# A change to a kernel

A Trainium2 kernel in raw Bass. Each change is traced through the code before it is run; then its result is given, and at the end why.

## The inputs

From the reference program:

~~~python
D_MODEL = 1024
BATCH = 1
SEQ = 2048
DEPTH = 1
CHUNK = 64
Q_BLOCK = 128
D_MIX = D_MODEL
D_ATTN = D_MIX // 2
D_RWKV = D_MIX - D_ATTN
DH_A = 64
DV_A = 2 * DH_A
H_A = D_ATTN // DV_A
ROT_DIM = DH_A // 4
ROPE_THETA = 500000.0
QK_NORM_EPS = 1e-6
SUBLN_EPS = 1e-5
RWKV_HEAD = 64
H_R = D_RWKV // RWKV_HEAD
DECAY_LORA = 64
AAA_LORA = 64
GATE_LORA = 128
LN_X_EPS = 64e-5
RWKV_COLS = 3 * D_RWKV + DECAY_LORA + AAA_LORA + GATE_LORA
D_IN = 3 * D_ATTN + RWKV_COLS
N_GROUPS = 4
EXPERTS_PER_GROUP = 8
N_EXPERTS = N_GROUPS * EXPERTS_PER_GROUP
TOP_K = 2
D_EXPERT = 512
MOE_BLOCK = 128
NORM_EPS = 1e-6
kernel_name = 'hymba_diffattn_rwkv7_hmoe_block'
_drawn_inputs = setup_inputs
def setup_inputs(seed: int = 0) -> dict:
    key = jax.random.key(seed)
    ks = iter(jax.random.split(key, 32))
    f32 = jnp.float32
    L = DEPTH
    nrm = lambda shape, sc: jax.random.normal(next(ks), shape, f32) * sc
    uni = lambda shape, lo, hi: jax.random.uniform(next(ks), shape, f32, lo, hi)
    return {
        'x': nrm((BATCH, SEQ, D_MODEL), 1.0),
        'ln1_g': 1.0 + nrm((L, D_MODEL), 0.02),
        'w_in': nrm((L, D_MODEL, D_IN), D_MODEL ** -0.5),
        'q_norm_g': 1.0 + nrm((L, DH_A), 0.02),
        'k_norm_g': 1.0 + nrm((L, DH_A), 0.02),
        'lambda_q1': nrm((L, DH_A), 0.1),
        'lambda_k1': nrm((L, DH_A), 0.1),
        'lambda_q2': nrm((L, DH_A), 0.1),
        'lambda_k2': nrm((L, DH_A), 0.1),
        'subln_g': 1.0 + nrm((L, DV_A), 0.02),
        'shift_mu': uni((L, RWKV_COLS), 0.0, 1.0),
        'w0': uni((L, D_RWKV), -6.5, -1.5),
        'w_lora_up': nrm((L, DECAY_LORA, D_RWKV), 0.1),
        'a0': nrm((L, D_RWKV), 0.1),
        'a_lora_up': nrm((L, AAA_LORA, D_RWKV), AAA_LORA ** -0.5),
        'g_lora_up': nrm((L, GATE_LORA, D_RWKV), GATE_LORA ** -0.5),
        'k_k': 0.85 + nrm((L, D_RWKV), 0.02),
        'k_a': 1.0 + nrm((L, D_RWKV), 0.02),
        'r_k': nrm((L, D_RWKV), 0.1),
        'ln_x_g': 1.0 + nrm((L, D_RWKV), 0.02),
        'ln_x_b': nrm((L, D_RWKV), 0.02),
        'w_out': nrm((L, D_MIX, D_MODEL), D_MIX ** -0.5),
        'ln2_g': 1.0 + nrm((L, D_MODEL), 0.02),
        'w_router_group': nrm((L, D_MODEL, N_GROUPS), D_MODEL ** -0.5),
        'b_router_group': nrm((L, N_GROUPS), 0.01),
        'w_router_expert': nrm((L, D_MODEL, N_EXPERTS), D_MODEL ** -0.5),
        'b_router_expert': nrm((L, N_EXPERTS), 0.01),
        'w_exp_gate': nrm((L, N_EXPERTS, D_MODEL, D_EXPERT), D_MODEL ** -0.5),
        'w_exp_up': nrm((L, N_EXPERTS, D_MODEL, D_EXPERT), D_MODEL ** -0.5),
        'w_exp_down': nrm((L, N_EXPERTS, D_EXPERT, D_MODEL), D_EXPERT ** -0.5),
    }
def setup_inputs(seed=0):
    import zlib
    import numpy as np
    out = dict(_drawn_inputs(seed))
    spreads = {}
    factors = {'k_norm_g': 8.992,
     'lambda_q1': 64.0,
     'w_lora_up': 2.739,
     'a0': 2.672,
     'k_k': 10.58,
     'k_a': 3.524,
     'ln_x_g': 9.498,
     'ln_x_b': 3.942,
     'b_router_group': 18.569,
     'b_router_expert': 13.527,
     'q_norm_g': 2.687,
     'lambda_k2': 3.045,
     'subln_g': 4.393,
     'ln2_g': 3.472}
    for name, (base, spread) in spreads.items():
        noise = np.random.default_rng([zlib.crc32(name.encode()), seed]).standard_normal(out[name].shape)
        drawn = base * np.exp(spread * noise) if base else spread * noise
        out[name] = __import__('jax').numpy.asarray(drawn.astype(out[name].dtype))
    for name, factor in factors.items():
        out[name] = (out[name] * factor).astype(out[name].dtype)
    return out
~~~

## The kernel

This version passes the check below. Parts that the changes do not touch are left out, as marked.

~~~python
from contextlib import ExitStack
import concourse.bass as bass
from concourse import mybir
import numpy as np
F32 = mybir.dt.float32
I32 = mybir.dt.int32
U32 = mybir.dt.uint32
ACT = mybir.ActivationFunctionType
ALU = mybir.AluOpType
AX = mybir.AxisListType.X
P = 128
D = 1024
S = 2048
KC = D // P
GT = 256
NG = S // GT
NT = S // P
DA = 512
# ... lines 19 to 21 left out
NPAIR = 4
C = 64
NCH = S // C
CPG = GT // C
ROW = 5 * C + 1
# ... lines 27 to 30 left out
BT = 64
NB = 2 * S // BT + 2 * NE
# ... lines 33 to 40 left out
class Pool:
    def __init__(self, nc, ctx, tag):
        self.nc, self.ctx, self.tag = nc, ctx, tag
    def sb(self, name, shape, dt=F32):
        return self.ctx.enter_context(self.nc.sbuf_tensor(f"{self.tag}_{name}", shape, dt))
    def ps(self, name, shape, dt=F32):
        return self.ctx.enter_context(self.nc.psum_tensor(f"{self.tag}_{name}", shape, dt))
    def sem(self, name):
        return self.ctx.enter_context(self.nc.semaphore(f"{self.tag}_{name}"))
class Count:
    def __init__(self, sem, turn, per):
        self.sem, self.turn, self.per, self.n = sem, turn, per, 0
# ... lines 53 to 64 left out
def middle(ap, n):
    return ap.unsqueeze(1).broadcast_to([ap.shape[0], n, ap.shape[1]])
# ... lines 67 to 70 left out
NM = len(MAIN)
AUX_A = {j: [] for j in range(NM)}
AUX_D = {j: [] for j in range(NM)}
TURNS = {j: [] for j in range(NM)}
# ... lines 75 to 87 left out
XT = GT // P
def project(nc, io, dr):
    with ExitStack() as ctx:
# ... lines 91 to 119 left out
        st = m.sb("st", [P, CPG, ROW])
# ... lines 121 to 132 left out
        s_first = m.sem("first")
# ... lines 134 to 141 left out
        s_xs = m.sem("xs")
# ... lines 143 to 159 left out
        s_apart = m.sem("apart")
# ... lines 161 to 164 left out
        s_act = m.sem("act")
        s_dve = m.sem("dve")
        o_st, o_bon, o_g, o_q, o_v = (m.sem(n) for n in ("o_st", "o_bon", "o_g", "o_q", "o_v"))
        block = ctx.enter_context(nc.Block())
# ... lines 169 to 231 left out
        def _(pool):
            with pool.Fori(0, NG) as g:
                pool.wait_ge(s_cs, 16 * g + 16)
                for p in range(8):
                    pool.wait_ge(s_qn, 8 * g + p + 3)
                    pool.wait_ge(s_qo, 8 * g + p + 1)
                    pool.tensor_tensor(m1[:, p % 2, :], qn[:, p % 2, :], cosin[:, 0, :], ALU.mult).then_inc(s_m1, 1)
        @block.tensor
        def _(pe):
# ... lines 241 to 249 left out
            def group(g, half):
                pe.wait_ge(s_xnT, XT * g + XT + 1)
                na = nd = 0
                for j, (kind, i) in enumerate(MAIN):
# ... lines 254 to 259 left out
                    for k in range(KC):
                        if kind == "v":
                            out, lhs, rhs = big[j % 2][:, 0:DA], xnT[:, half, k, i * P:(i + 1) * P], w_in[:, k, 2 * DA:3 * DA]
                        else:
                            c0 = 3 * DA + i * P if kind == "mix" else i * P
                            out, lhs, rhs = big[j % 2][:, 0:GT], w_in[:, k, c0:c0 + P], xnT[:, half, k, :]
# ... lines 266 to 269 left out
                    for what, p in AUX_A[j]:
# ... lines 271 to 273 left out
                        if what == "w":
                            pe.wait_ge(s_tanh, g + 1)
                            lhs, rhs = loras[0:64, 0, cs], lot[0:64, 0, :]
                        elif what == "a":
                            pe.wait_ge(s_mixed, RT * g + 3)
                            lhs, rhs = loras[64:128, 0, cs], lo[64:128, 0, :]
                        elif what == "g":
                            pe.wait_ge(s_sig, g + 1)
                            lhs, rhs = loras[:, 1, cs], lot[:, 1, :]
                        elif what == "kk":
                            pe.wait_ge(s_ksq, 4 * g + p + 1)
                            lhs, rhs = ones2[:, :], ksq[:, :]
                        else:
                            pe.wait_ge(s_evac, NM * g + 15 + p + 3)
                            lhs, rhs = ones2[:, :], qsq[:, p % 2, :]
# ... lines 289 to 301 left out
        def _(act):
# ... lines 303 to 323 left out
            with act.Fori(0, NG) as g:
                ch = Count(s_act, g + 1, XT)
                na = 0
                for j, (kind, i) in enumerate(MAIN):
# ... lines 328 to 357 left out
                    for what, p in AUX_A[j]:
                        act.wait_ge(s_aa, NA * g + na + 1)
                        src = aux_a[na % 2][:, 0:GT]
# ... lines 361 to 376 left out
        def _(dve):
# ... lines 378 to 395 left out
            def group(g, half):
# ... lines 397 to 400 left out
                for j, (kind, i) in enumerate(MAIN):
# ... lines 402 to 405 left out
                    if kind == "mix":
                        u = ubuf[:, j % 2, :]
                        if j < 2:
                            dst = lo[:, j, :]
                        else:
                            dst = krv[:, (j - 2) // 3 % 2, (j - 2) % 3, :]
# ... lines 412 to 425 left out
                    for what, p in AUX_A[j]:
                        ready = NA * g + ORDER_A.index((what, p)) + 3
                        if what == "kk":
# ... lines 429 to 442 left out
                            dve.tensor_copy(st[:, :, 5 * C:5 * C + 1], chunked(dec[:, 0, :])[:, :, C - 1:C]).then_inc(s_prep, 1)
# ... lines 444 to 449 left out
                    for what, p in AUX_D[j]:
                        dve.wait_ge(s_ad, ND * g + nd + 1)
                        src = aux_d[nd % 2][:, 0:GT]
                        nd += 1
                        dve.wait_ge(o_bon, 64 * g + 16 * p + 16)
                        dve.tensor_tensor(bon[:, :], src, krv[:, p % 2, 2, :], ALU.mult).then_inc(s_ad_free, 1)
                    for p in TURNS[j]:
# ... lines 457 to 460 left out
                        dve.sem_inc(s_apart, 1)
# ... lines 462 to 466 left out
                    for what, p in AUX_A[j]:
                        if what == "w":
                            k, r = krv[:, p % 2, 0, :], krv[:, p % 2, 1, :]
                            dve.wait_ge(s_aa_free, NA * g + ORDER_A.index(("a", p)) + 3)
# ... lines 471 to 495 left out
def width(u):
# ... lines 497 to 523 left out
def attend(nc, io, dr, keep):
    with ExitStack() as ctx:
# ... lines 526 to 549 left out
        s_ld = [m.sem(f"ld{x}") for x in range(2)]
# ... lines 551 to 563 left out
        s_dve = m.sem("dve")
        block = ctx.enter_context(nc.Block())
        STEPS = attention_steps()
        def after(eng, sem, n):
            if n > 0:
                eng.wait_ge(sem, n)
        @block.sync
        def _(sp):
            def load(h):
                x = h % 2
                after(sp, s_sc, NU_H * (h - 1))
                sp.dma_start(qT[x][:, :], dr["qk"][h]).then_inc(s_ld[x], 16)
                sp.dma_start(kT[x][:, :], dr["qk"][h + H_A]).then_inc(s_ld[x], 16)
                after(sp, s_pv, NU_H * (h - 1))
                sp.dma_start(vh[x][:, :, :], dr["v"][:, h * P:(h + 1) * P].rearrange("(t p) n -> p t n", p=P))\
                    .then_inc(s_ldv[x], 16)
            for dst, src in ((lams[:, :, :], io["lams"]), (mask[:, :, :], io["c_mask"]), (ident[:, :], io["c_ident"])):
                sp.dma_start(dst, src).then_inc(s_const, 16)
            load(0)
            for h in range(1, H_A):
                load(h)
        @block.tensor
        def _(pe):
            pe.wait_ge(s_const, 48)
            for kind, u in STEPS:
                if kind == "scores":
                    t, s = UNITS[u]
                    h, i, w = t // NT, t % NT, width(u)
                    if u == first_unit(h * NT):
                        pe.wait_ge(s_ld[h % 2], 32 * (h // 2) + 32)
# ... lines 594 to 604 left out
                if kind == "turn":
                    pe.wait_ge(s_pd, u + 1)
                    after(pe, s_pt, u - 1)
                    for b in range(width(u) // P):
# ... lines 609 to 611 left out
                if kind == "values":
# ... lines 613 to 617 left out
                    if s == 0:
                        after(pe, s_o, t - 1)
                    for b in range(width(u) // P):
# ... lines 621 to 624 left out
        @block.scalar
        def _(act):
            act.wait_ge(s_lam, 3)
            act.activation(lam[:, 2:4], lam[:, 0:2], ACT.Exp).then_inc(s_lam, 1)
            for kind, u in STEPS:
                if kind == "soft":
                    (t, s), w = UNITS[u], width(u)
                    act.wait_ge(s_mx, u + 1)
                    after(act, s_pd, u + 1 - RE)
                    for c in range(2):
                        ins = act.activation(e[:, u % RE, c, 0:w], sc[u % 2][:, c, 0:w], ACT.Exp,
                                             bias=nmx[:, t % RE, c, s:s + 1], accum_out=sums[:, t % RE, c, s:s + 1])
                    ins.then_inc(s_exp, 1)
                if kind == "maxima":
                    t = u
                    n = t % NT // 4 + 1
                    act.wait_ge(s_df, t + 1)
                    act.activation(f[:, t % RE, :, 0:n], f[:, t % RE, :, 0:n], ACT.Exp).then_inc(s_f, 1)
                if kind == "turn":
                    w = width(u)
                    act.wait_ge(s_tr, u + 1)
                    after(act, s_pv, u - 1)
                    act.activation(pt[:, u % 2, 0:w], ptp[u % 2][:, 0:w], ACT.Copy).then_inc(s_pt, 1)
        @block.gpsimd
        def _(pool):
            for kind, u in STEPS:
                if kind == "scale":
                    (t, s), w = UNITS[u], width(u)
                    pool.wait_ge(s_cf, t + 1)
                    after(pool, s_pd, u - 1)
                    pool.tensor_scalar(tt[:, u % 2, 0:w], e[:, u % RE, 1, 0:w], cf[:, t % RE, 1, s:s + 1], None,
                                       ALU.mult).then_inc(s_t, 1)
        @block.vector
        def _(dve):
            dve.wait_ge(s_const, 48)
            pairs = lams[:, :, :].rearrange("p (a b) n -> p a b n", b=2)
            dve.tensor_tensor(pairs[:, :, 0, :], pairs[:, :, 0, :], pairs[:, :, 1, :], ALU.mult).then_inc(s_lam, 2)
            dve.wait_ge(s_lam, 2)
            dve.tensor_reduce(lam[:, 0:2], pairs[:, :, 0, :], AX, ALU.add).then_inc(s_lam, 1)
# ... lines 664 to 669 left out
            ch = Count(s_dve, 0, 5 * NT * H_A)
            for kind, u in STEPS:
                if kind == "soft":
                    (t, s), w = UNITS[u], width(u)
# ... lines 674 to 689 left out
                    link(dve, ch, dve.tensor_tensor(rs, rd, sign[:, :], ALU.mult))
                    dve.tensor_tensor(cf[:, r, :, 0:n], f[:, r, :, 0:n], wide(rs, n), ALU.mult).then_inc(s_cf, 1)
                    dve.wait_ge(s_cf, t + 1)
                if kind == "combine":
                    (t, s), w = UNITS[u], width(u)
                    dve.wait_ge(s_t, u + 1)
                    after(dve, s_tr, u - 3)
                    dve.scalar_tensor_tensor(pd[:, u % 4, 0:w], e[:, u % RE, 0, 0:w],
                                             cf[:, t % RE, 0, s:s + 1], tt[:, u % 2, 0:w], ALU.mult, ALU.add)\
                        .then_inc(s_pd, 1)
                if kind == "out":
                    t = u
                    dve.wait_ge(s_pv, last_unit(t) + 1)
# ... lines 703 to 941 stand in the diff
        m = Pool(nc, ctx, "me")
        self.dr, self.blank = dr, io["c_blank"]
        self.before = m.sb("before", [P, P])
        self.ones = m.sb("ones", [P, P])
        self.caps = m.sb("caps", [P, 2, NE])
        self.bnum = m.sb("bnum", [P, 2])
        self.w_out = keep["w_out"]
        self.w_rt = m.sb("w_rt", [P, KC, 4 + NE])
        self.b_rt = m.sb("b_rt", [P, 4 + NE])
        self.cols = keep["cols"]
        self.subln = m.sb("subln", [P, P])
        self.ident = keep["ident"]
        self.mean2 = m.sb("mean2", [P, P])
        self.giota = m.sb("giota", [P, NE])
        self.eiota = m.sb("eiota", [P, NE])
        self.bg = m.sb("bg", [P, 2, 2, NPAIR, GT])
        self.s_const, self.s_wout, self.s_blank = m.sem("const"), m.sem("wout"), m.sem("blank")
        self.s_bg = [m.sem(f"bg_ld{x}") for x in range(2)]
        self.consts = [(self.w_rt[:, :, :], io["w_rt"]),
# ... lines 961 to 963 left out
                       (self.before[:, :], io["c_before"]), (self.ones[:, :], io["c_ones"]),
# ... lines 965 to 967 left out
    def load_bg(self, sp, T):
        for n, src in enumerate((self.dr["bonus"], self.dr["g"])):
            sp.dma_start(self.bg[:, T % 2, n], src[:, :, T * GT:(T + 1) * GT].rearrange("a p n -> p a n"))\
                .then_inc(self.s_bg[T % 2], 16)
    def ahead(self, sp):
        sp.dma_start(self.dr["table"].rearrange("(p n) w -> p (n w)", p=P), self.blank).then_inc(self.s_blank, 16)
        for dst, src in self.consts:
            sp.dma_start(dst, src).then_inc(self.s_const, 16)
# ... lines 976 to 978 left out
class Weights:
    def __init__(self, nc, io, res, ctx):
        m = Pool(nc, ctx, "ew")
        self.io = io
        self.wgu = [res[:, c:c + 2 * KC * DE].rearrange("p (k a n) -> p k a n", k=KC, a=2) for c in (0, 2 * NT * DA)]
        self.wd = [res[:, 2 * KC * DE + x * 4 * D:2 * KC * DE + (x + 1) * 4 * D].rearrange("p (k n) -> p k n", n=D)
                   for x in range(2)]
        self.s_wi = [m.sem(f"wi{x}") for x in range(2)]
        self.s_wo = [m.sem(f"wo{x}") for x in range(2)]
    def gate_up(self, sp, e, x):
        for n, src in enumerate((self.io["w_exp_gate"], self.io["w_exp_up"])):
            sp.dma_start(self.wgu[x][:, :, n, :], src[0, e].rearrange("a (k p) n -> p (a k) n", p=P)).then_inc(self.s_wi[x], 16)
    def down(self, sp, e, x):
        sp.dma_start(self.wd[x], self.io["w_exp_down"][0, e].rearrange("a (k p) n -> p (a k) n", p=P)).then_inc(self.s_wo[x], 16)
def merge(nc, io, dr, keep, early, weights):
    with ExitStack() as ctx:
# ... lines 995 to 999 left out
        before, ones, caps, bnum = early.before, early.ones, early.caps, early.bnum
# ... lines 1001 to 1008 left out
        mix = m.sb("mix", [P, 2, 2 * NPAIR, GT])
# ... lines 1010 to 1012 left out
        st = m.sb("st", [P, 3, XT])
# ... lines 1014 to 1047 left out
        s_init = m.sem("init")
# ... lines 1049 to 1060 left out
        s_apart = m.sem("apart")
# ... lines 1062 to 1069 left out
        block = ctx.enter_context(nc.Block())
# ... lines 1071 to 1080 left out
        def half(i, x, ahead):
            return i + (x + ahead) // 2, (x + ahead) % 2
        @block.sync
        def _(sp):
# ... lines 1085 to 1087 left out
            def turn(i, x, prep, mean, main, late):
# ... lines 1089 to 1100 left out
                for t in range(XT):
                    rows = bass.ds(T * GT + t * P, P)
                    sp.wait_ge(s_h, 2 * T + t + 2)
                    sp.dma_start(io["out"][0, rows, :], hb[:, t, :]).then_inc(o_h[t], 16)
# ... lines 1105 to 1107 left out
                    sp.dma_start(dr["hn"][rows, :], hn[:, t, :]).then_inc(o_hn[t], 16)
# ... lines 1109 to 1118 left out
        def _(pool):
            pool.iota(ids[:, :], [[P, NT]], base=0, channel_multiplier=1).then_inc(s_ids, 1)
            pool.wait_ge(s_ids, 1)
            pool.tensor_scalar(rec[:, :, :, 0], wide(ids[:, :], 2), 0.0, None, ALU.add).then_inc(s_tok, 1)
            pool.wait_ge(s_tok, 1)
            pool.wait_ge(early.s_blank, 16)
            for tile in range(NT):
                pool.wait_ge(s_place, tile + 1)
                for n in range(2):
                    pool.indirect_dma_start(dr["table"], bass.IndirectOffsetOnAxis(slot[:, tile, n:n + 1], 0),
                                            rec[:, tile, n, :], None).then_inc(o_sc, 16)
            pool.wait_ge(o_sc, 16 * 2 * NT)
            pool.wait_ge(s_seat, 1)
            seats = dr["table"].rearrange("(n t) w -> n (t w)", t=BT)
            for n in range(2):
                pool.indirect_dma_start(keep["tb"][:, n, :, :].rearrange("p t w -> p (t w)"), None, seats,
                                        bass.IndirectOffsetOnAxis(keep["seat"][:, n:n + 1], 0)).then_inc(keep["s_tb"][n], 16)
        @block.tensor
        def _(pe):
            def project_tile(i, x, t, between=None):
                T = 2 * i + x
                tok = slice(t * P, (t + 1) * P)
# ... lines 1141 to 1183 left out
            def averages(out_sem, src):
# ... lines 1185 to 1187 left out
            def turn(i, x, prep, mean, main, late):
# ... lines 1189 to 1222 left out
        def _(act):
# ... lines 1224 to 1239 left out
            def turn(i, x, prep, mean, main, late):
# ... lines 1241 to 1276 left out
        def _(dve):
# ... lines 1278 to 1359 left out
            def turn(i, x, prep, mean, main, late):
# ... lines 1361 to 1446 left out
        rows = m.sb("rows", [P, 2 * P], U32)
# ... lines 1448 to 1462 left out
        py = m.ps("py", [P, 512])
# ... lines 1464 to 1484 left out
        s_apart = m.sem("apart")
        s_apart_pe = m.sem("apart_pe")
        block = ctx.enter_context(nc.Block())
        def pairs(eng):
            return eng.value_load(keep["turns"][0:1, 0:1], min_val=NE - 1, max_val=NB // 2 - 1)
# ... lines 1490 to 1496 left out
        def _(sp):
            def refill(i, q):
                n, first = blocks_of(sp, 4 * i + q - 2)
                sp.wait_ge(s_pgu, first + n)
                weights.gate_up(sp, bass.ds(EPG * q + i, 1), q % 2)
                sp.wait_ge(s_py, first + n)
                weights.down(sp, bass.ds(EPG * q + i, 1), q % 2)
            for q in range(2, 4):
                refill(0, q)
            with sp.Fori(1, EPG) as i:
                for q in range(4):
                    refill(i, q)
# ... lines 1509 to 1608 left out
            def turn(i, x, n, first):
                pe.wait_ge(s_wi[1 - x], 32 * (i + x) + 32)
                pe.sem_inc(s_apart_pe, 1)
                body(below(first + n, NB - 1), 1 - x, below(first + n - 1, NB - 1), i, x)
# ... lines 1613 to 1675 left out
            def add(b, x, turn):
                dve.wait_ge(s_py, b + 1)
                dve.wait_ge(s_acc[x], 16 * turn + 16)
                dve.wait_ge(o_y, 16 * b + 16)
                dve.scalar_tensor_tensor(yb[x][:, :], py[:, :], gates[:, bass.ds(b, 1)], acc[x][:, :],
                                         ALU.mult, ALU.add).then_inc(s_yb, 1)
# ... lines 1682 to 1709 left out
    dr = {
        "qk": scratch("qk_s", [8, P, S]), "v": scratch("v_s", [S, DA]),
        "chunks": scratch("chunks_s", [NCH, P, NPAIR, ROW]),
        "hn": scratch("hn_s", [S, D]), "table": scratch("table_s", [TABLE, 2]), "spare": scratch("spare_s", [2, P, 1]),
        "bonus": scratch("bonus_s", [NPAIR, P, S]), "g": scratch("g_s", [NPAIR, P, S]),
    }
# ... lines 1716 to 1741 left out
    half = 8
# ... lines 1743 to 1758 left out
    mgb = np.concatenate([one((row < col) & (row // 16 == col // 16)), past], 1)
    mgk = np.concatenate([one(row < col), past], 1)
# ... lines 1761 to 1775 left out
def kernel(**inputs):
# ... lines 1777 to 1789 left out
    both = np.concatenate([np.asarray(inputs["w_router_group"])[0], np.asarray(inputs["w_router_expert"])[0]], 1)
    arrays["w_rt"] = np.ascontiguousarray(both.reshape(KC, P, 4 + NE).transpose(1, 0, 2))
    both = np.concatenate([np.asarray(inputs["b_router_group"])[0], np.asarray(inputs["b_router_expert"])[0]])
# ... lines 1793 to 1798 left out
    io = {n: nc.dram_tensor(f"in_{n}", a.shape, mybir.dt.from_np(a.dtype), kind="ExternalInput").ap()
# ... lines 1800 to 1804 left out
~~~

## The check

Each version is built for the chip and then run in the instruction-level simulator with its race detector on. The run must end, and the outputs must be finite and agree with the reference within bounds. A version can fail by a data race, a semaphore race, a deadlock, NaN or inf, wrong values, a read of memory that it has not written, or a refusal by the build. The simulator fills memory that was never written with NaN and refuses most reads of bytes that still belong to an earlier tile. The race detector takes semaphore waits and drains, with what follows from them, as order. Queue order serves between TensorE's matmuls and transposes, except in the row-tile case below; on another engine it does not order a compute instruction's write after an earlier compute instruction's read, whatever the distance. It also counts as data races, when nothing orders them, two engines on one PSUM bank and 32-partition quadrant, reads included; two matmuls from different row tiles of one tiling mode into one bank and quadrant; and two Pool instructions in which different Q7 cores both read or both write the same 16 partitions, the cores being counted from each operand's start partition. A wait on an engine's compute instruction covers its earlier compute instructions. Most reads of SBUF or PSUM bytes last written under another tensor's name are refused, padding included.

## Change 1, to the kernel above

~~~diff
--- before.py
+++ after.py
@@ -703,239 +703,265 @@
                     h, i = t // NT, t % NT
                     dve.tensor_copy(keep["o"][:, i, h * P:(h + 1) * P], op[t % 2][:, 0:P]).then_inc(s_o, 1)
             ch.end("attend, VectorE")
-SERIAL = ("s1", "s2", "s3", "y1", "y2", "y3")
-PE_ORDER = ("gl", "gb", "s1", "r1", "s2", "r2", "tok", "r3", "s3", "r4", "y1", "r5", "y2", "r6", "y3", "r7", "gk", "r8")
-ACT_ORDER = ("s1", "r1", "s2", "r2", "tok", "r3", "r5", "y3", "r7")
-DVE_ORDER = ("gl", "gb", "r2", "r3", "r4", "s3", "r6", "gk", "r8")
-class Pieces:
-    def __init__(self, sem, order, c, has_pre=True, has_serial=True):
-        self.sem = sem
-        self.base = sum(n not in SERIAL for n in order) + len(order) * c if has_serial else 0
-        self.names = [n for n in order if (has_pre or n in SERIAL) and (has_serial or n not in SERIAL)]
-    def before(self):
-        return self.base
-    def after(self, name):
-        return self.base + (self.names.index(name) + 1)
+PE_TURN = (("s1", 0), ("gl", 3), ("r1", 2), ("gb", 3), ("s2", 0), ("r5", 1), ("r2q", 2), ("r2p", 2), ("s3", 0), ("r6", 1),
+           ("tok", 2), ("r3q", 2), ("r3l", 2), ("r7", 1), ("y1", 0), ("r4", 2), ("y2", 0), ("r8", 1), ("s0", 1), ("gk", 2))
+ACT_TURN = (("s1", 0), ("r1", 2), ("s2", 0), ("r5", 1), ("r2p", 2), ("tok", 2), ("r3l", 2), ("r7", 1), ("y", 0))
+DVE_TURN = (("gl", 3), ("gb", 3), ("w0", 3), ("r2q", 2), ("s3", 0), ("r6", 1), ("st", 0), ("r3q", 2), ("r4", 2), ("r8", 1),
+            ("gk", 2))
+AHEAD = 3
+RING = 4
+LOADS = 5
+def counts(turn):
+    order = [(name, k + ahead) for k in range(-AHEAD, NCH) for name, ahead in turn if 0 <= k + ahead < NCH]
+    return {key: n + 1 for n, key in enumerate(order)}
 def recur(nc, io, dr, keep, ahead):
     with ExitStack() as ctx:
         m = Pool(nc, ctx, "rw")
-        raw = m.sb("raw", [P, 2, NPAIR, ROW])
-        cin = [m.sb(f"cin{x}", [P, NPAIR, ROW]) for x in range(2)]
+        cin = [m.sb(f"cin{n}", [P, NPAIR, ROW]) for n in range(LOADS)]
         eye = m.sb("eye", [P, C])
         mgb = m.sb("mgb", [P, 2 * C])
         mgk = m.sb("mgk", [P, 2 * C])
         mgl = m.sb("mgl", [P, 3, C])
-        gb = [m.sb(f"gb{x}", [P, NPAIR, 2 * C]) for x in range(2)]
-        gk = [m.sb(f"gk{x}", [P, NPAIR, 2 * C]) for x in range(2)]
-        gl = m.sb("gl", [P, NPAIR, 3, C])
-        w = m.sb("w", [P, NPAIR, 3, C])
-        lu4 = m.sb("lu4", [P, 2, NPAIR, C])
+        gl = [m.sb(f"gl{n}", [P, NPAIR, 3, C]) for n in range(RING)]
+        gb = [m.sb(f"gb{n}", [P, NPAIR, 2 * C]) for n in range(RING)]
+        gk = [m.sb(f"gk{n}", [P, NPAIR, 2 * C]) for n in range(RING)]
+        tbk = [m.sb(f"tbk{n}", [P, NPAIR, 2 * C]) for n in range(RING)]
+        tv = [m.sb(f"tv{n}", [P, NPAIR, C]) for n in range(RING)]
+        w0 = [m.sb(f"w0{n}", [P, NPAIR, C]) for n in range(2)]
+        q5 = [m.sb(f"q5{n}", [P, NPAIR, C]) for n in range(2)]
+        state = [m.sb(f"state{n}", [P, NPAIR, C]) for n in range(2)]
+        w2 = m.sb("w2", [P, NPAIR, 2 * C])
+        w4 = m.sb("w4", [P, NPAIR, 2 * C])
         l8 = m.sb("l8", [P, NPAIR, C])
-        q = [m.sb(f"q{n}", [P, NPAIR, C]) for n in range(4)]
-        ty = m.sb("ty", [P, 2, 2, NPAIR, C])
-        q5 = [m.sb(f"q5{x}", [P, NPAIR, C]) for x in range(2)]
-        tbk = [m.sb(f"tbk{x}", [P, NPAIR, 2, C]) for x in range(2)]
-        tv = [m.sb(f"tv{x}", [P, NPAIR, C]) for x in range(2)]
+        q0, q1, q2, q3 = (m.sb(f"q{n}", [P, NPAIR, C]) for n in range(4))
+        ty = [m.sb(f"ty{n}", [P, NPAIR, 2 * C]) for n in range(2)]
         sa0 = m.sb("sa0", [P, NPAIR, C])
         sa = m.sb("sa", [P, NPAIR, C])
         ds_ = m.sb("ds", [P, NPAIR, C])
-        state = m.sb("state", [P, NPAIR, C])
         y = keep["y"]
-        ps = [m.ps(f"ps{n}", [P, 512]) for n in range(8)]
+        ps = [m.ps(f"ps{n}", [P, NPAIR, 4 * C]) for n in range(4)]
         s_const = m.sem("const")
-        s_ld = [m.sem(f"ld{x}") for x in range(2)]
-        s_cin = m.sem("cin_done")
+        s_ld = [m.sem(f"ld{n}") for n in range(LOADS)]
         s_pe = m.sem("pe")
         s_act = m.sem("act")
         s_dve = m.sem("dve")
         s_init = m.sem("init")
-        s_dchain = m.sem("dchain")
-        s_masked = m.sem("masked")
-        s_apart, s_apart2 = m.sem("apart"), m.sem("apart2")
+        s_apart = m.sem("apart")
         block = ctx.enter_context(nc.Block())
-        TURNS = NCH // 2 - 1
-        def quarter(n, k=0):
-            return ps[n][:, 256 * k:256 * k + 256].rearrange("p (a n) -> p a n", n=C)
-        def pairs(n, width=2 * C):
-            return ps[n][:, :].rearrange("p (a n) -> p a n", n=width)
+        on_pe, on_act, on_dve = counts(PE_TURN), counts(ACT_TURN), counts(DVE_TURN)
+        HALVES = [slice(0, C), slice(C, P)]
+        LO, HI, PAIR = slice(0, C), slice(C, 2 * C), slice(0, 2 * C)
+        def live(c):
+            return 0 <= c < NCH
+        def token_half(p, r):
+            return HALVES[r] if p < NPAIR // 2 else HALVES[1 - r]
+        def banks(k):
+            a, b, c, d = 0, 1, 2, 3
+            for _ in range(k + AHEAD):
+                a, b, c, d = d, a, c, b
+            return ps[a], ps[b], ps[c], ps[d]
         @block.sync
         def _(sp):
             for dst, src in ((eye[:, :], io["c_eye"]), (mgb[:, :], io["c_mgb"]), (mgk[:, :], io["c_mgk"]),
                              (mgl[:, :, :], io["c_mgl"])):
                 sp.dma_start(dst, src).then_inc(s_const, 16)
-            for x in range(2):
-                sp.dma_start(raw[:, x], dr["chunks"][x]).then_inc(s_ld[x], 16)
+            for c in range(LOADS):
+                sp.dma_start(cin[c][:, :, :], dr["chunks"][c]).then_inc(s_ld[c], 16)
             ahead(sp)
-            for i in range(TURNS):
-                for x in range(2):
-                    sp.wait_ge(s_cin, 2 * i + x + 1)
-                    sp.dma_start(raw[:, x], dr["chunks"][2 * i + x + 2]).then_inc(s_ld[x], 16)
-        @block.gpsimd
-        def _(pool):
-            for x in range(2):
-                pool.wait_ge(s_ld[x], 16)
-                pool.tensor_copy(cin[x][:, :, :], raw[:, x]).then_inc(s_cin, 1)
-            for i in range(TURNS):
-                for x in range(2):
-                    pool.wait_ge(s_ld[x], 16 * i + 32)
-                    pool.wait_ge(s_pe, Pieces(s_pe, PE_ORDER, 2 * i + x).after("y1"))
-                    pool.wait_ge(s_dve, Pieces(s_dve, DVE_ORDER, 2 * i + x).after("s3"))
-                    pool.sem_inc(s_apart2, 1)
-                    pool.tensor_copy(cin[x][:, :, :], raw[:, x]).then_inc(s_cin, 1)
-        HALVES = [slice(0, C), slice(C, P)]
+            for c in range(LOADS, NCH):
+                sp.wait_ge(s_pe, on_pe["y1", c - LOADS])
+                sp.wait_ge(s_dve, on_dve["st", c - LOADS])
+                sp.dma_start(cin[c % LOADS][:, :, :], dr["chunks"][c]).then_inc(s_ld[c % LOADS], 16)
         @block.tensor
         def _(pe):
-            def half(c, x, has_pre=True, has_serial=True):
-                a = Pieces(s_act, ACT_ORDER, c, has_pre, has_serial)
-                d = Pieces(s_dve, DVE_ORDER, c, has_pre, has_serial)
-                nx = 1 - x if has_serial else x
-                def product(out, lhs, rhs, start=True, stop=True):
-                    return pe.matmul(out, lhs, rhs, start=start, stop=stop)
-                def every(*products, parted=True):
-                    if parted:
-                        pe.sem_inc(s_apart, 1)
-                    for p in range(NPAIR):
-                        for f in products:
-                            for rows in HALVES:
-                                ins = f(p, rows)
-                    ins.then_inc(s_pe, 1)
-                A, R, B, K, V = (slice(n * C, (n + 1) * C) for n in range(5))
-                AR = slice(0, 2 * C)
-                U = slice(0, C)
-                if has_pre:
-                    pe.wait_ge(s_cin, c + 2 if has_serial else 1)
-                    every(lambda p, r: product(quarter(1)[r, p, :], cin[nx][r, p, A], cin[nx][r, p, B]))
-                    every(lambda p, r: product(pairs(0)[r, p, :], cin[nx][r, p, B], cin[nx][r, p, AR]), parted=False)
-                if has_serial:
-                    pe.wait_ge(s_dve, d.before())
-                    pe.wait_ge(s_act, a.before())
-                    every(lambda p, r: product(quarter(2)[r, p, :], cin[x][r, p, A], state[r, p, :], stop=False),
-                          lambda p, r: product(quarter(2)[r, p, :], gk[x][r, p, 0:C], tv[x][r, p, :], start=False))
-                if has_pre:
-                    pe.wait_ge(s_dve, d.after("gb"))
-                    every(lambda p, r: product(pairs(3)[r, p, 0:C], gl[r, p, 0, :], gb[nx][r, p, U]),
-                          lambda p, r: product(pairs(3)[r, p, C:2 * C], gb[nx][r, p, U], gl[r, p, 0, :]))
-                if has_serial:
-                    pe.wait_ge(s_act, a.after("s1"))
-                    every(lambda p, r: product(quarter(4)[r, p, :], q5[x][r, p, :], sa0[r, p, :]))
-                if has_pre:
-                    pe.wait_ge(s_act, a.after("r1"))
-                    every(lambda p, r: product(pairs(5)[r, p, :], w[r, p, 2, :], w[r, p, 0:2, :].rearrange("p a n -> p (a n)")),
-                          lambda p, r: product(quarter(6)[r, p, :], w[r, p, 1, :], w[r, p, 2, :]))
-                    every(lambda p, r: product(pairs(7)[r, p, 0:C], cin[nx][r, p, B], eye[r, :]),
-                          lambda p, r: product(pairs(7)[r, p, C:2 * C], cin[nx][r, p, K], eye[r, :]),
-                          lambda p, r: product(quarter(1)[r, p, :], cin[nx][r, p, V], eye[r, :]), parted=False)
-                    pe.wait_ge(s_act, a.after("r2"))
-                    pe.wait_ge(s_dve, d.after("r2"))
-                    every(lambda p, r: product(quarter(0)[r, p, :], lu4[r, 0, p, :], q[0][r, p, :]),
-                          lambda p, r: product(quarter(2)[r, p, :], lu4[r, 1, p, :], lu4[r, 0, p, :]))
-                if has_serial:
-                    pe.wait_ge(s_act, a.after("s2"))
-                    every(lambda p, r: product(quarter(3)[r, p, :], tbk[x][r, p, 0, :], sa[r, p, :], stop=False),
-                          lambda p, r: product(quarter(3)[r, p, :], tbk[x][r, p, 1, :], tv[x][r, p, :], start=False))
-                if has_pre:
-                    pe.wait_ge(s_act, a.after("r3"))
-                    pe.wait_ge(s_dve, d.after("r3"))
-                    every(lambda p, r: product(quarter(4)[r, p, :], l8[r, p, :], q[1][r, p, :]))
-                if has_serial:
-                    every(lambda p, r: product(quarter(5)[r, p, :], state[r, p, :], cin[x][r, p, R], p == 0, False), parted=False)
-                if has_pre:
-                    pe.wait_ge(s_dve, d.after("r4"))
-                    every(lambda p, r: product(quarter(6, 0)[r, p, :], q[2][r, p, :], eye[r, :]),
-                          lambda p, r: product(quarter(6, 1)[r, p, :], gl[r, p, 1, :], q[2][r, p, :]))
-                if has_serial:
-                    every(lambda p, r: product(quarter(5)[r, p, :], tv[x][r, p, :], gk[x][r, p, C:2 * C], False, False),
-                          parted=False)
-                if has_pre:
-                    pe.wait_ge(s_act, a.after("r5"))
-                    every(lambda p, r: product(quarter(0)[r, p, :], ty[r, 0, 0, p, :], ty[r, 0, 1, p, :]))
-                if has_serial:
-                    every(lambda p, r: product(quarter(5)[r, p, :], sa[r, p, :], gb[x][r, p, C:2 * C], False, p == NPAIR - 1),
-                          parted=False)
-                if has_pre:
-                    pe.wait_ge(s_dve, d.after("r6"))
-                    every(lambda p, r: product(quarter(7, 0)[r, p, :], q[3][r, p, :], eye[r, :]),
-                          lambda p, r: product(quarter(7, 1)[r, p, :], gl[r, p, 2, :], q[3][r, p, :]))
-                    every(lambda p, r: product(pairs(2)[r, p, :], cin[nx][r, p, K], cin[nx][r, p, AR]), parted=False)
-                    pe.wait_ge(s_act, a.after("r7"))
-                    every(lambda p, r: product(quarter(4)[r, p, :], ty[r, 1, 0, p, :], ty[r, 1, 1, p, :]))
+            A, R, B, K, V = (slice(n * C, (n + 1) * C) for n in range(5))
+            AR = slice(0, 2 * C)
+            def product(out, lhs, rhs, start=True, stop=True):
+                return pe.matmul(out, lhs, rhs, start=start, stop=stop)
+            def every(*products):
+                for j in range(NPAIR // 2):
+                    for f in products:
+                        for p in (j, j + NPAIR // 2):
+                            for r in range(2):
+                                ins = f(p, HALVES[r], token_half(p, r))
+                ins.then_inc(s_pe, 1)
+            def first(p):
+                return p % (NPAIR // 2) == 0
+            def turn(k):
+                S_, B_, A_, N_ = k, k + 1, k + 2, k + 3
+                ba, bb, bc, bd = banks(k)
+                xs, xa, xn = cin[S_ % LOADS], cin[A_ % LOADS], cin[N_ % LOADS]
+                if live(S_):
+                    if S_ > 0:
+                        pe.wait_ge(s_dve, on_dve["st", S_ - 1])
+                    pe.wait_ge(s_pe, on_pe["s0", S_])
+                    every(lambda p, r, t: product(ba[t, p, LO], xs[r, p, A], state[S_ % 2][r, p, :], False, not first(p)))
+                if live(N_):
+                    pe.wait_ge(s_ld[N_ % LOADS], 16 * (N_ // LOADS) + 16)
+                    if live(k):
+                        pe.wait_ge(s_dve, on_dve["r8", k])
+                    every(lambda p, r, t: product(bb[t, p, LO], xn[r, p, A], xn[r, p, B]))
+                if live(A_):
+                    pe.wait_ge(s_dve, on_dve["w0", A_])
+                    if live(k - 1):
+                        pe.wait_ge(s_act, on_act["y", k - 1])
+                    elif live(k + 1):
+                        pe.wait_ge(s_act, on_act["tok", k + 1])
+                    g, u = gl[A_ % RING], gb[A_ % RING]
+                    every(lambda p, r, t: product(bc[t, p, LO], g[t, p, 0, :], u[t, p, LO]),
+                          lambda p, r, t: product(bc[t, p, HI], u[t, p, LO], g[t, p, 0, :]))
+                if live(N_):
+                    if live(k + 1):
+                        pe.wait_ge(s_dve, on_dve["gk", k + 1])
+                    every(lambda p, r, t: product(bd[t, p, PAIR], xn[r, p, B], xn[r, p, AR]))
+                if live(S_):
+                    pe.wait_ge(s_dve, on_dve["r8", S_])
+                    pe.wait_ge(s_act, on_act["s1", S_])
+                    every(lambda p, r, t: product(ba[t, p, LO], q5[S_ % 2][t, p, :], sa0[t, p, :]))
+                if live(B_):
+                    pe.wait_ge(s_dve, on_dve["r4", B_])
+                    if live(N_):
+                        pe.wait_ge(s_dve, on_dve["gl", N_])
+                    g1 = gl[B_ % RING]
+                    every(lambda p, r, t: product(bb[r, p, LO], q2[t, p, :], eye[t, :]),
+                          lambda p, r, t: product(bb[r, p, HI], g1[t, p, 1, :], q2[t, p, :]))
+                if live(A_):
+                    pe.wait_ge(s_act, on_act["r1", A_])
+                    every(lambda p, r, t: product(bc[t, p, LO], w2[t, p, HI], w0[A_ % 2][t, p, :]))
+                    if live(N_):
+                        pe.wait_ge(s_dve, on_dve["gb", N_])
+                    elif live(B_):
+                        pe.wait_ge(s_dve, on_dve["gk", B_])
+                    every(lambda p, r, t: product(bd[t, p, LO], w2[t, p, HI], w2[t, p, LO]),
+                          lambda p, r, t: product(bd[t, p, HI], w2[t, p, LO], w2[t, p, HI]))
+                if live(S_):
+                    pe.wait_ge(s_act, on_act["s2", S_])
+                    tb_, v_ = tbk[S_ % RING], tv[S_ % RING]
+                    every(lambda p, r, t: product(ba[r, p, LO], tb_[t, p, LO], sa[t, p, :], True, False),
+                          lambda p, r, t: product(ba[r, p, LO], tb_[t, p, HI], v_[t, p, :], False, True))
+                if live(B_):
+                    pe.wait_ge(s_act, on_act["r5", B_])
+                    every(lambda p, r, t: product(bb[t, p, LO], ty[0][r, p, LO], ty[0][r, p, HI]))
+                if live(A_):
+                    pe.wait_ge(s_dve, on_dve["r2q", A_])
+                    every(lambda p, r, t: product(bc[t, p, 0:C], xa[r, p, B], eye[r, :]),
+                          lambda p, r, t: product(bc[t, p, C:2 * C], xa[r, p, K], eye[r, :]),
+                          lambda p, r, t: product(bc[t, p, 2 * C:3 * C], xa[r, p, V], eye[r, :]))
+                    pe.wait_ge(s_act, on_act["r2p", A_])
+                    every(lambda p, r, t: product(bd[t, p, LO], w4[t, p, HI], q0[t, p, :]))
+                    if live(S_):
+                        pe.wait_ge(s_dve, on_dve["s3", S_])
+                    every(lambda p, r, t: product(ba[t, p, LO], w4[t, p, LO], w4[t, p, HI]))
+                if live(B_):
+                    pe.wait_ge(s_dve, on_dve["r6", B_])
+                    g2 = gl[B_ % RING]
+                    every(lambda p, r, t: product(bb[r, p, LO], q3[t, p, :], eye[t, :]),
+                          lambda p, r, t: product(bb[r, p, HI], g2[t, p, 2, :], q3[t, p, :]))
+                if live(S_):
+                    if live(A_):
+                        pe.wait_ge(s_act, on_act["tok", A_])
+                    elif live(k - 1):
+                        pe.wait_ge(s_act, on_act["y", k - 1])
+                    every(lambda p, r, t: product(bc[r, p, LO], state[S_ % 2][r, p, :], xs[r, p, R], first(p), False))
+                if live(A_):
+                    pe.wait_ge(s_dve, on_dve["r3q", A_])
+                    pe.wait_ge(s_act, on_act["r3l", A_])
+                    every(lambda p, r, t: product(bd[t, p, LO], l8[t, p, :], q1[t, p, :]))
+                if live(S_):
+                    pe.wait_ge(s_pe, on_pe["y1", S_])
+                    v_, k_, u_ = tv[S_ % RING], gk[S_ % RING], gb[S_ % RING]
+                    every(lambda p, r, t: product(bc[r, p, LO], v_[t, p, :], k_[t, p, HI], False, False),
+                          lambda p, r, t: product(bc[r, p, LO], sa[t, p, :], u_[t, p, HI], False, not first(p)))
+                if live(B_):
+                    pe.wait_ge(s_act, on_act["r7", B_])
+                    if not live(A_) and live(S_):
+                        pe.wait_ge(s_dve, on_dve["s3", S_])
+                    every(lambda p, r, t: product(ba[t, p, LO], ty[1][r, p, LO], ty[1][r, p, HI]))
+                    pe.wait_ge(s_dve, on_dve["gk", B_])
+                    pe.wait_ge(s_act, on_act["tok", B_])
+                    if live(A_):
+                        pe.wait_ge(s_dve, on_dve["r4", A_])
+                    k0, v0 = gk[B_ % RING], tv[B_ % RING]
+                    every(lambda p, r, t: product(bd[t, p, LO], k0[t, p, LO], v0[t, p, :], first(p), False))
+                if live(A_):
+                    every(lambda p, r, t: product(bb[t, p, PAIR], xa[r, p, K], xa[r, p, AR]))
             pe.wait_ge(s_const, 64)
             pe.wait_ge(s_init, 1)
-            half(0, 0, has_serial=False)
-            for c in range(NCH - 1):
-                half(c, c % 2)
-            half(NCH - 1, 1, has_pre=False)
+            for k in range(-AHEAD, NCH):
+                turn(k)
         @block.scalar
         def _(act):
-            def half(c, x, has_pre=True, has_serial=True):
-                t = Pieces(s_pe, PE_ORDER, c, has_pre, has_serial)
-                nx = 1 - x if has_serial else x
-                def piece(name, *copies):
-                    act.wait_ge(s_pe, t.after(name))
-                    for dst, src in copies:
-                        ins = act.activation(dst, src, ACT.Copy)
-                    ins.then_inc(s_act, 1)
-                if has_serial:
-                    piece("s1", (sa0[:, :, :], quarter(2)))
-                if has_pre:
-                    piece("r1", (w[:, :, 1:3, :].rearrange("p a b n -> p a (b n)"), pairs(3)))
-                if has_serial:
-                    piece("s2", (sa[:, :, :], quarter(4)))
-                if has_pre:
-                    piece("r2", (lu4[:, 0], quarter(6)))
-                    piece("tok", (tbk[nx][:, :, :, :].rearrange("p a b n -> p a (b n)"), pairs(7)), (tv[nx][:, :, :], quarter(1)))
-                    piece("r3", (l8[:, :, :], quarter(2)))
-                    piece("r5", (ty[:, 0].rearrange("p a b n -> p (a b n)"), ps[6][:, :]))
-                if has_serial:
-                    piece("y3", (y[:, :, bass.ds(c * C, C)], quarter(5)))
-                if has_pre:
-                    piece("r7", (ty[:, 1].rearrange("p a b n -> p (a b n)"), ps[7][:, :]))
-            half(0, 0, has_serial=False)
-            for c in range(NCH - 1):
-                half(c, c % 2)
-            half(NCH - 1, 1, has_pre=False)
+            def copy(name, c, *pairs):
+                act.wait_ge(s_pe, on_pe["y2" if name == "y" else name, c])
+                for dst, src in pairs:
+                    ins = act.activation(dst, src, ACT.Copy)
+                ins.then_inc(s_act, 1)
+            def turn(k):
+                S_, B_, A_ = k, k + 1, k + 2
+                ba, bb, bc, bd = banks(k)
+                if live(S_):
+                    copy("s1", S_, (sa0[:, :, :], ba[:, :, LO]))
+                if live(A_):
+                    copy("r1", A_, (w2[:, :, :], bc[:, :, PAIR]))
+                if live(S_):
+                    copy("s2", S_, (sa[:, :, :], ba[:, :, LO]))
+                if live(B_):
+                    copy("r5", B_, (ty[0][:, :, :], bb[:, :, PAIR]))
+                if live(A_):
+                    copy("r2p", A_, (w4[:, :, :], bd[:, :, PAIR]))
+                    copy("tok", A_, (tbk[A_ % RING][:, :, :], bc[:, :, PAIR]), (tv[A_ % RING][:, :, :], bc[:, :, 2 * C:3 * C]))
+                    copy("r3l", A_, (l8[:, :, :], ba[:, :, LO]))
+                if live(B_):
+                    copy("r7", B_, (ty[1][:, :, :], bb[:, :, PAIR]))
+                if live(S_):
+                    copy("y", S_, (y[:, :, S_ * C:(S_ + 1) * C], bc[:, :, LO]))
+            for k in range(-AHEAD, NCH):
+                turn(k)
         @block.vector
         def _(dve):
-            def half(c, x, has_pre=True, has_serial=True):
-                t = Pieces(s_pe, PE_ORDER, c, has_pre, has_serial)
-                d = Pieces(s_dve, DVE_ORDER, c, has_pre, has_serial)
-                nx = 1 - x if has_serial else x
-                def add(name, bank, old, new):
-                    dve.wait_ge(s_pe, t.after(name))
-                    if name == "r2":
-                        dve.tensor_copy(lu4[:, 1], pairs(bank)[:, :, C:2 * C])
-                        src = pairs(bank)[:, :, 0:C]
-                    else:
-                        src = quarter(bank)
-                    dve.tensor_tensor(new[:, :, :], src, old, ALU.add).then_inc(s_dve, 1)
-                if has_pre:
-                    dve.wait_ge(s_pe, t.after("gl"))
-                    dve.tensor_tensor(gl[:, :, :, :], quarter(1).unsqueeze(2).broadcast_to([P, NPAIR, 3, C]),
+            def add(name, c, new, src, old):
+                dve.wait_ge(s_pe, on_pe[name, c])
+                dve.tensor_tensor(new[:, :, :], src, old[:, :, :], ALU.add).then_inc(s_dve, 1)
+            def turn(k):
+                S_, B_, A_, N_ = k, k + 1, k + 2, k + 3
+                ba, bb, bc, bd = banks(k)
+                if live(N_):
+                    dve.wait_ge(s_pe, on_pe["gl", N_])
+                    dve.tensor_tensor(gl[N_ % RING][:, :, :, :], bb[:, :, LO].unsqueeze(2).broadcast_to([P, NPAIR, 3, C]),
                                       mgl[:, :, :].unsqueeze(1).broadcast_to([P, NPAIR, 3, C]), ALU.mult).then_inc(s_dve, 1)
-                    dve.wait_ge(s_pe, t.after("gb"))
-                    dve.tensor_tensor(gb[nx][:, :, :], pairs(0), middle(mgb[:, :], NPAIR), ALU.mult).then_inc(s_masked, 1)
-                    dve.wait_ge(s_masked, c + 2 if has_serial else 1)
-                    dve.tensor_tensor(w[:, :, 0, :], gb[nx][:, :, 0:C], middle(eye[:, :], NPAIR), ALU.add).then_inc(s_dve, 1)
-                    add("r2", 5, w[:, :, 0, :], q[0])
-                    add("r3", 0, q[0][:, :, :], q[1])
-                    add("r4", 4, q[1][:, :, :], q[2])
-                if has_serial:
-                    dve.wait_ge(s_pe, t.after("y1"))
-                    dve.tensor_tensor(ds_[:, :, :], quarter(3), state[:, :, :], ALU.add).then_inc(s_dchain, 1)
-                    dve.wait_ge(s_dchain, c + 1)
-                    dve.tensor_tensor(state[:, :, :], ds_[:, :, :], cin[x][:, :, 5 * C:5 * C + 1].broadcast_to([P, NPAIR, C]),
-                                      ALU.mult).then_inc(s_dve, 1)
-                if has_pre:
-                    add("r6", 0, q[2][:, :, :], q[3])
-                    dve.wait_ge(s_pe, t.after("gk"))
-                    dve.tensor_tensor(gk[nx][:, :, :], pairs(2), middle(mgk[:, :], NPAIR), ALU.mult).then_inc(s_dve, 1)
-                    add("r8", 4, q[3][:, :, :], q5[nx])
-            dve.memset(state[:, :, :], 0.0).then_inc(s_init, 1)
+                    dve.wait_ge(s_pe, on_pe["gb", N_])
+                    dve.tensor_tensor(gb[N_ % RING][:, :, :], bd[:, :, PAIR], middle(mgb[:, :], NPAIR), ALU.mult)\
+                        .then_inc(s_dve, 1)
+                    dve.wait_ge(s_dve, on_dve["gb", N_])
+                    dve.tensor_tensor(w0[N_ % 2][:, :, :], gb[N_ % RING][:, :, LO], middle(eye[:, :], NPAIR), ALU.add)\
+                        .then_inc(s_dve, 1)
+                if live(A_):
+                    add("r2q", A_, q0, bc[:, :, LO], w0[A_ % 2])
+                if live(S_):
+                    add("s3", S_, ds_, ba[:, :, LO], state[S_ % 2])
+                if live(B_):
+                    add("r6", B_, q3, bb[:, :, LO], q2)
+                if live(S_):
+                    dve.wait_ge(s_dve, on_dve["s3", S_])
+                    dve.tensor_tensor(state[1 - S_ % 2][:, :, :], ds_[:, :, :],
+                                      cin[S_ % LOADS][:, :, 5 * C:5 * C + 1].broadcast_to([P, NPAIR, C]), ALU.mult)\
+                        .then_inc(s_dve, 1)
+                if live(A_):
+                    dve.wait_ge(s_dve, on_dve["r2q", A_])
+                    add("r3q", A_, q1, bd[:, :, LO], q0)
+                    dve.wait_ge(s_dve, on_dve["r3q", A_])
+                    add("r4", A_, q2, bd[:, :, LO], q1)
+                if live(B_):
+                    dve.wait_ge(s_dve, on_dve["r6", B_])
+                    add("r8", B_, q5[B_ % 2], ba[:, :, LO], q3)
+                if live(A_):
+                    dve.wait_ge(s_pe, on_pe["gk", A_])
+                    dve.tensor_tensor(gk[A_ % RING][:, :, :], bb[:, :, PAIR], middle(mgk[:, :], NPAIR), ALU.mult)\
+                        .then_inc(s_dve, 1)
+            dve.memset(state[0][:, :, :], 0.0).then_inc(s_init, 1)
             dve.wait_ge(s_const, 64)
-            half(0, 0, has_serial=False)
-            for c in range(NCH - 1):
-                half(c, c % 2)
-            half(NCH - 1, 1, has_pre=False)
+            for k in range(-AHEAD, NCH):
+                turn(k)
 NEG = -1e30
 class Early:
     def __init__(self, nc, io, dr, keep, ctx):
~~~

### Trace

1. Hunks in order.
- The piece-order tables become `PE_TURN`, `ACT_TURN`, `DVE_TURN` with chunk offsets. `Pieces` becomes `counts`.
- SBUF: `raw` goes. `cin` becomes 5 slots. `gl`, `gb`, `gk`, `tbk`, `tv` become rings of 4. `w0` and `state` get 2 slots, `q5` keeps 2. `w2`, `w4` are new.
- PSUM: eight one-bank tensors become four of `[P, NPAIR, 4 * C]`.
- Semaphores: `s_ld` grows to 5. `s_cin`, `s_dchain`, `s_masked`, `s_apart2` go.
- The Pool block goes and SP loads `cin` directly.
- PE, ACT and DVE are rewritten as 35 turns, k = -3..31, with roles S=k, B=k+1, A=k+2, N=k+3, and PSUM rotated by `banks`.

2. Do the counts match the issued order? PE emits s1, gl, r1, gb, s2, r5, r2q, r2p, s3, r6, tok, r3q, r3l, r7, y1, r4, y2, r8, s0, gk, which is `PE_TURN`. ACT emits s1, r1, s2, r5, r2p, tok, r3l, r7, y, and DVE gl, gb, w0, r2q, s3, r6, st, r3q, r4, r8, gk. Both match. `counts` and the `live` tests drop the same pieces at both ends. Turn -3 is gl, gb only, so `on_pe["gl",0]`=1 and `on_pe["gb",0]`=2. Each semaphore has one incrementing engine. Each `s_ld` slot has one load in flight, since the next waits for readers of the previous chunk.

3. Banks. A tensor is 4*256*4 = 4096 bytes, two banks; four fill all 16 KiB. Pairs 0,1 sit in the first bank and 2,3 in the second. `banks(-3)`=(0,1,2,3), `banks(-2)`=(3,0,2,1), `banks(-1)`=(1,3,2,0), `banks(0)`=(0,1,2,3). Hence new ba = old bd, new bb = old ba, new bd = old bb, and bc is always ps[2].

4. Do matmuls of different row tiles meet inside one `every`? In gl, row half r writes half t. Pairs 0,1 have t=r and pairs 2,3 have t=1-r, in another bank. Thus each bank and quadrant gets one row tile per call. The same holds for r-to-r, t-to-t and t-to-r calls.

5. Do they meet between calls? In ba: s0 (row t) then s1 (row r) is split by `pe.wait_ge(s_pe, on_pe["s0", S_])`. s1 to s2 is split by ACT s1, s2 to s3 by ACT s2, s3 to r3l by DVE s3. r3l to r8 is split by the ACT r3l wait placed before r4. In bb: gl to r5 by DVE gl, r5 to r6 by ACT r5, r6 to r7 by DVE r6, r7 to gk by the ACT r7 wait before r8. In bd: gb to r2p by DVE gb; r2p, r3q, r4 and s0 all use row t. In bc: r2q to tok by DVE r2q, tok to y1 by ACT tok, y1 to y2 by the `s_pe` wait, y2 to the next r1 by ACT y. All closed for a middle turn.

6. Edges. Turn -2: gb(1) goes to ps[1], which held gl(0); the wait for w0(0) covers that DVE read. r3l(0) goes to ps[3], which held gb(0); w0(0) covers it too. gk(0) goes to ps[0] after gl(1), covered by the r2q(0) wait. Turn -1: gl(2) goes to ps[3], last read by ACT r3l(0), waited before r4(0). r3l(1) goes to ps[1], last read by DVE r4(0), waited before r5(0). r1(1) takes the tok(0) branch. Turn 0 waits tok(1), r8(0), gk(1). Turn 29 has no N: r2p takes the `gk, B_` branch, and r5 follows the r8(29) wait. Turn 30 has no A: y1 waits y(29), r8 waits s3(30), s0 follows gk(31). Turn 31 has S only, and its y1 waits y(30). Every edge has its wait.

7. Could ACT and DVE touch one bank together, where even two reads count? Every evacuation waits for its own PE call, and the next PE call on that tensor has waited for the evacuation before it. The engines therefore alternate.

8. Written bits. The Trainium skill's PSUM page says `first_mm` clears the bits of the whole bank on the quadrants written. s0 starts on `first(p)`, pairs 0 and 2, which `every` issues first. Pairs 1 and 3 then overwrite on clear bits. Between s0 and s1 only gk writes, in another tensor, so s1 with start False adds. y1 and y2 behave likewise in bc, since only r4 in bd falls between them. In s3 both products of a pair end before the bank's next pair starts. The sums survive.

9. SBUF writes after reads.
- `q2`: r4(A) writes after DVE r6(B) read it; `dve.wait_ge(s_dve, on_dve["r3q", A_])` covers r6, and PE r5(B) precedes PE r4(A).
- `q0`: the next r2q waits PE, which already waited DVE r3q.
- `q1`: PE waited r4 at r5(B) before the next r3q.
- `q3`: PE waited r8 before the next r6.
- `w0`: chunk c+2 is written at turn c-1 after the gb wait, past r2q(c).
- `state`: st(k) writes the other slot, after s3(k), hence after y1(k-1).
- `ds_`: the next s3 follows PE's wait on st.
- `gb`, `gk`, `tv`, `tbk` are last read at turn c; chunk c+4 is written at turn c+1 or c+2 after later PE calls.
- `sa0`, `sa`, `w2`, `w4`, `l8`, `ty` are rewritten after a PE call that follows the previous readers in order.

10. First reads and loads. `state[0]` is memset before `s_init`; `state[1]` is written by st(0) and read by s1(1) after the st wait. `cin` for chunk 5 waits y1(0) and st(0), the last PE and DVE readers of slot 0. gl(5) at turn 2 needs it, so turn 0 can finish without it. DVE reaches the decay column through PE's load wait.

11. Deadlock? In turn k, apart from the load wait, PE's waits name pieces of earlier turns, PE calls already issued or their evacuations. DVE r2q needs PE r2q, issued before s3; DVE r3q needs PE r3q, issued before r4; ACT tok needs PE tok, issued before y1. No piece waits for one after it in the cycle.

12. Algebra. w2 LO is gl^T·gb and HI is gb^T·gl, as old w[1] and w[2]. q0 = HI^T·w0 + w0. w4 LO and HI equal old `lu4[1]` and `lu4[0]`, and l8 = LO^T·HI. r5 moves token halves to head halves and r6 moves back through `ty[0][r]` to `bb[t]`, so the add with `q2` aligns. r7 and r8 do the same. s3 returns to half r, matching `state`. The masks and `eye` must be equal in both halves. Their builders are partly left out, though unswapped heads in both halves already used them.

13. Legality. Operands of a matmul share a half; outputs start at 0 or 64, and widths stay under one bank. VectorE takes one PSUM input per instruction and both engines write fp32 to SBUF. Pool is idle. A transposed half writes column 64 from row 0; the skill composes tiles at positions `(32i, 32j)`.

14. Space. Old `recur` tensors sum to 58,432 bytes per partition, new ones to 89,168: growth of 30,736. `keep`, `res` and the rest of `Early` are partly left out, so the total cannot be formed. This stays the open risk.

15. Weighing: no race, deadlock or wrong value was found. The riskiest new access is s1 accumulating onto s0 across turns and row tiles, closed by the `on_pe["s0", S_]` wait. The unseen SBUF total is the main doubt. The forecast is a pass.

Verdict before the run: it passes the check (chance of passing: 82 in 100).

### Result

The version passed the check. It also gave the right result on a Trainium2 chip.

## Why change 1 passed

A near version failed with a data race:

~~~text
PsumBankConflict: PSUM bank conflict (core 0): PE WRITE(rw_ps0) and the earlier DVE READ(rw_ps0) both use PSUM bank 0, partitions 0-31, and nothing orders them: the earlier instruction is DVE instruction #2570 and engine PE is only synchronized with DVE instructions through #2569.
Prior Instruction I-18184 : DVE TensorTensor wait:S[rw_pe]>=607 out=[dt.float32@rw_gk2_set:[[512, 128], [1, 512]]] in=[dt.float32@rw_ps0_set:[[1024, 128], [256, 4], [1, 128]], dt.float32@rw_mgk_set:[[128, 128], [0, 4], [1, 128]]] op=AluOpType.mult  update:S[rw_dve]++1
[cut]
~~~

From that version to this one:

~~~diff
--- before.py
+++ after.py
@@ -831,4 +831,6 @@
                     if live(N_):
                         pe.wait_ge(s_dve, on_dve["gb", N_])
+                    elif live(B_):
+                        pe.wait_ge(s_dve, on_dve["gk", B_])
                     every(lambda p, r, t: product(bd[t, p, LO], w2[t, p, HI], w2[t, p, LO]),
                           lambda p, r, t: product(bd[t, p, HI], w2[t, p, LO], w2[t, p, HI]))
~~~

The weakest place is turn 29, the first without chunk N (29 + 3 = 32). There `banks(29)` gives `bd` = ps0, which was `bb` in turn 28, where VectorE evacuates gk(30).

In earlier turns `pe.wait_ge(s_dve, on_dve["gk", k + 1])` guards that reuse, but it stands under `if live(N_)` and falls away with gb. The first PE write into `bd` is then r2p(31). The added `elif live(B_): pe.wait_ge(s_dve, on_dve["gk", B_])` makes it wait for gk(30).

The near version lacks only those two lines. Its message names a VectorE read of `rw_ps0` that writes `rw_gk2` and waits for `rw_pe` at 607. Slot 2 is 30 % 4, and 607 is gk(30): 640 PE increments less 18, 10 and 5 in turns 29, 30 and 31. PE was synchronized only through VectorE instruction #2569, likely r8(29), which `pe.wait_ge(s_dve, on_dve["r8", S_])` names and which directly precedes gk(30) in `DVE_TURN`. The PE write is not printed; likely it is r2p(31).

The rule comes from the message and the check: two engines on one PSUM bank and quadrant need an order. The Trainium skill calls this a hardware error. The version also gave the right result on a chip; the near version on a chip is not run.

The trace in hindsight. The forecast was right. Step 6 decided it: "r2p takes the `gk, B_` branch" is the line the near version lacks, though step 15 named s1 onto s0 as the riskiest access instead.

One step is false. Step 14: "Old `recur` tensors sum to 58,432 bytes per partition, new ones to 89,168". The printed shapes give 60,480 and 91,216; both sums are 2,048 short, the size of `eye`, `mgb`, `mgk` and `mgl` together. The growth of 30,736 is right.

The result settles the open SBUF total, which rested on left-out allocations. It also settles, for these inputs, step 12's equal mask halves, whose builders are partly left out.

To carry over. When a software-pipelined kernel rotates PSUM tensors between roles, check in the draining turns whether a wait guarded by a piece that has dropped out also protected the next writer of the same tensor.
